# A change to a kernel

A Trainium2 kernel in Tile. Each change is traced through the code before it is run; then its result is given, and at the end why.

## The inputs

From the reference program:

~~~python
D_MODEL = 1024
BATCH = 1
SEQ = 512
DEPTH = 1
MIX_WIDTH = D_MODEL
CONV_WIDTH = MIX_WIDTH // 2
CONV_GROUPS = 8
CONV_K = 3
RET_WIDTH = MIX_WIDTH - CONV_WIDTH
RET_HEADS = 4
RET_HEAD_DIM = RET_WIDTH // RET_HEADS
RET_CHUNK = 128
ROPE_BASE = 10000.0
D_FF = 4 * D_MODEL
NORM_EPS = 1e-6
IN_COLS = 3 * CONV_WIDTH + 4 * RET_WIDTH
HEAD_DIM = 64
N_FOX_HEADS = 8
N_DSA_HEADS = 8
N_IDX_HEADS = 4
IDX_DIM = 64
TOPK_MAX = 256
Q_BLOCK = 128
N_BUCKETS = 32
MAX_DISTANCE = 128
D_FF_2 = 4 * D_MODEL
EPS = 1e-6
FOX_W = N_FOX_HEADS * HEAD_DIM
DSA_W = N_DSA_HEADS * HEAD_DIM
SPLIT_SIZES = [
    FOX_W, FOX_W, FOX_W,
    N_FOX_HEADS,
    DSA_W, DSA_W, DSA_W,
    N_IDX_HEADS * IDX_DIM,
    IDX_DIM,
    N_IDX_HEADS,
    D_MODEL, D_MODEL,
]
D_IN = int(sum(SPLIT_SIZES))
SPLIT_POINTS = [int(v) for v in np.cumsum(SPLIT_SIZES)[:-1]]
_drawn_inputs = setup_inputs
def setup_inputs(seed=0):
    out = dict(first_inputs(seed))
    for name, value in second_inputs(seed + 1).items():
        if name != "x":
            out[name + "_2"] = value
    return out
def setup_inputs(seed=0):
    import zlib
    import numpy as np
    out = dict(_drawn_inputs(seed))
    spreads = {}
    factors = {'ret_norm_g': 2.887,
     'g_norm1_2': 5.156,
     'b_forget_2': 7.234,
     'g_norm2_2': 3.928,
     'g_final_2': 2.906}
    for name, (base, spread) in spreads.items():
        noise = np.random.default_rng([zlib.crc32(name.encode()), seed]).standard_normal(out[name].shape)
        drawn = base * np.exp(spread * noise) if base else spread * noise
        out[name] = __import__('jax').numpy.asarray(drawn.astype(out[name].dtype))
    for name, factor in factors.items():
        out[name] = (out[name] * factor).astype(out[name].dtype)
    return out
~~~

## The kernel

This version passes the check below. Parts that the changes do not touch are left out, as marked.

~~~python
import numpy as np
import concourse.bass as bass
from concourse import mybir
F32 = mybir.dt.float32
F32R = mybir.dt.float32r
AF = mybir.ActivationFunctionType
OP = mybir.AluOpType
AX = mybir.AxisListType
S = 512
D = 1024
NT = S // 128
KT = D // 128
EPS = 1e-6
NEG = -1.0e30
LOWEST = -3.0e38
# ... lines 16 to 21 stand in the diff
for _n, _c in VECS:
    VOFF[_n] = _o
    _o += _c
NV = _o
def weight_groups():
    g = []
    def full(key, w, c0, n, r0=0):
        for j in range(n):
            g.append(((key, j), w, r0, 8, c0 + 256 * j, 256))
    full("rq", "w_in", 1536, 2)
    full("rk", "w_in", 2048, 2)
    full("rv", "w_in", 2560, 2)
    full("rg", "w_in", 3072, 2)
    for half in range(2):
        for key, c0 in (("cc", 512), ("ch", 1024), ("cb", 0)):
            g.append(((key, half), "w_in", 0, 8, c0 + 256 * half, 256))
    full("wo", "w_out", 0, 4)
    for up, down in (((0, 1), 0), ((2,), 1), ((3,), 2), ((), 3)):
        for c in up:
            full("up%d" % c, "w_up", 1024 * c, 4)
        full("dn%d" % down, "w_down", 0, 4, 1024 * down)
    full("qi", "w_in_2", 3080, 1)
    for j in range(2):
        g.append((("qf", j), "w_in_2", 0, 8, 256 * j, 256))
        g.append((("kf", j), "w_in_2", 0, 8, 512 + 256 * j, 256))
        g.append((("vf", j), "w_in_2", 0, 8, 1024 + 256 * j, 256))
    full("qd", "w_in_2", 1544, 2)
    full("kd", "w_in_2", 2056, 2)
    full("vd", "w_in_2", 2568, 2)
    full("gf", "w_in_2", 3404, 4)
    for j in range(2):
        g.append((("bf", j), "w_branch_fox_2", 0, 4, 512 * j, 512))
    full("gd", "w_in_2", 4428, 4)
    for j in range(2):
        g.append((("bd", j), "w_branch_dsa_2", 0, 4, 512 * j, 512))
    full("wo2", "w_out_2", 0, 4)
    for up, down in (((0, 1), 0), ((2,), 1), ((3,), 2), ((), 3)):
        for c in up:
            full("m%d" % c, "w_mlp1_2", 1024 * c, 4)
        for hf in range(2):
            for kk in range(2):
                g.append((("o%d" % down, 2 * hf + kk), "w_mlp2_2", 1024 * down + 512 * kk, 4, 512 * hf, 512))
# ... lines 64 to 66 left out
def laid_out(inp):
    f = {k: np.asarray(v) for k, v in inp.items()}
    out = {}
    x = f["x"].reshape(S, D)
    out["x_t"] = x.T.reshape(KT, 128, S).transpose(1, 0, 2)
    k = shape_constants()
    vecs = np.concatenate([f[n].reshape(-1, 128) for n, _ in VECS], 0).T
    out["consts"] = np.concatenate([vecs] + [k.pop(n) for n in ("k_ident", "k_mask", "k_ind")], 1)
    out.update(k)
    w = np.empty((len(GROUPS), 128, 2048), np.float32)
    for j, (_, name, r0, nk, c0, nc_) in enumerate(GROUPS):
        w[j] = f[name][r0:r0 + 128 * nk, c0:c0 + nc_].reshape(nk, 128, nc_).transpose(1, 0, 2).reshape(128, 2048)
    out["wts"] = w
    sm = np.zeros((8, 128, 128), np.float32)
    wi2 = f["w_in_2"].reshape(8, 128, -1)
    sm[:, :, 0:68] = wi2[:, :, 3336:3404]
    sm[:, :, 96:104] = wi2[:, :, 1536:1544]
    out["wsmall"] = sm.transpose(1, 0, 2)
# ... lines 85 to 88 left out
def shape_constants():
    half = 64
    inv = (1.0 / (10000.0 ** (np.arange(half) / half)).astype(np.float32)).astype(np.float32)
    ang = (np.arange(S, dtype=np.float32)[:, None] * inv[None, :]).astype(np.float32)
# ... lines 93 to 95 left out
    x = np.arange(S)[None, :] - np.arange(128)[:, None]
    dec = []
    for h in range(4):
        g = np.log(1.0 - 2.0 ** (-5.0 - h))
        dec.append(np.where(x >= 0, np.exp(g * np.maximum(x, 0)), 0.0) * 128 ** -0.5)
# ... lines 101 to 113 left out
def dap(ap, off, dims):
    return bass.AP(tensor=ap.tensor, offset=ap.offset + off, ap=dims)
class Kern:
# ... lines 117 to 122 left out
    def S8(self, shape, dt=F32, name="s8t"):
        return self.s8.tile(shape, dt, tag="s8", name=name)
    def act(self, nk, dt, name):
        aps = []
        for t0 in range(0, nk, 4):
            t = self.S8([128, min(4, nk - t0), S], dt, name)
            aps += [t[:, j, :] for j in range(min(4, nk - t0))]
        return aps
    def W5(self, name, dt=F32, n=S):
        return self.wk.tile([128, n], dt, tag="w5", name=name)
    def X4(self, name, n=D):
        return self.wk.tile([128, n], F32, tag="x4", bufs=3, name=name)
    def P(self, tag, name):
        return self.ps.tile([128, S], F32, tag=tag, bufs={"M": 3, "A": 2, "B": 2, "C": 1}[tag], name=name)
    def small(self, n, name):
        return self.sm.tile([128, n], F32, tag="sm", name=name)
# ... lines 139 to 146 left out
    def wdma(self, j):
# ... lines 148 to 150 left out
        if GROUPS[j][0] == ("qi", 0):
            raw = self.S8([128, nk, ncol], F32, "raw")
        else:
            raw = self.wp.tile([128, nk, ncol], F32, tag="raw", bufs=2, name="raw")
        self.nc.sync.dma_start(raw, self.I["wts"][j].rearrange("p (k c) -> p k c", k=nk))
        self.gdma[j] = raw
    def wsplit(self, j, part, parts=2, by_k=False):
# ... lines 158 to 163 left out
        if j not in self.gsplit:
            if GROUPS[j][0] in (("rq", 0), ("qi", 0), ("m0", 0), ("m0", 1)):
                hi, lo = (self.S8([128, nk, ncol], F32R, "wqi") for _ in range(2))
            else:
                hi = self.wp.tile([128, nk, ncol], F32R, tag="whi", bufs=2, name="whi")
                lo = self.wp.tile([128, nk, ncol], F32R, tag="wlo", bufs=2, name="wlo")
            self.gsplit[j] = (hi, lo, set())
        hi, lo, done = self.gsplit[j]
        if (part, parts) in done:
            return
        done.add((part, parts))
        if by_k:
            ks = slice(part * nk // parts, (part + 1) * nk // parts)
            a, b, c = raw[:, ks, :], hi[:, ks, :], lo[:, ks, :]
        else:
            cs = slice(part * ncol // parts, (part + 1) * ncol // parts)
# ... lines 180 to 191 left out
        mm(ps, lh, rh, start=start, stop=False)
        mm(ps, lh, rl, start=False, stop=False)
        mm(ps, ll, rh, start=False, stop=stop)
    def tiles_T(self, cols, xh, xl, ts=slice(0, S), ks=None, part=(True, True), pss=None):
# ... lines 196 to 198 left out
        if pss is None:
            pss = [self.P(self.banks.pop(0) if self.banks else "M" if j < 3 else "C", "mmps")[:, :n]
                   for j in range(len(cols))]
        for k in ks:
            for ps, (hi, lo, m) in zip(pss, cols):
                cs = slice(m * 128, (m + 1) * 128)
# ... lines 205 to 207 left out
    def tile_N(self, ps, hi, lo, i, xh, xl, k0=0, nk=8, start=True, stop=True):
        mm = self.nc.tensor.matmul
        ts = slice(i * 128, (i + 1) * 128)
# ... lines 211 to 260 left out
    def rstd(self, dst, ss, n, width, bias=EPS):
        ms = self.small(width, "ms")
        if isinstance(bias, float):
            self.nc.vector.tensor_scalar(ms, ss, 1.0 / n, bias, op0=OP.mult, op1=OP.add)
        else:
            self.nc.vector.scalar_tensor_tensor(ms, ss, 1.0 / n, bias, op0=OP.mult, op1=OP.add)
        self.nc.gpsimd.tensor_tensor(dst, ms, self.mhalf[:, :width], op=OP.pow)
    def colsum(self, ps1, sq, i):
        self.nc.tensor.matmul(ps1, sq[:, i * 128:(i + 1) * 128], self.ones[:, 0:1], start=True, stop=True)
    def hilo(self, hi, lo, src, scale=None):
        nc = self.nc
        if scale is None:
            nc.scalar.activation(hi, src, AF.Copy)
            nc.vector.tensor_tensor(lo, src, hi.bitcast(F32), op=OP.subtract)
        else:
            nc.scalar.mul(hi, src, scale)
            nc.vector.scalar_tensor_tensor(lo, src, scale, hi.bitcast(F32), op0=OP.mult, op1=OP.subtract)
    def bcast_cols(self, cols, tag, name):
        ps = self.P(tag, name)
        for i in range(cols.shape[1]):
            self.nc.tensor.transpose(ps[:, i * 128:(i + 1) * 128], cols[:, i:i + 1].to_broadcast([128, 128]),
                                     self.ident)
        return ps[:, :128 * cols.shape[1]]
    def norm_apply(self, items):
        nc = self.nc
        last = None
        for hi, lo, src, g, rB, shift in items:
            t = self.W5("na")[:, :src.shape[1]]
            nc.vector.scalar_tensor_tensor(t, src, g, rB, op0=OP.mult, op1=OP.mult)
            nc.scalar.activation(hi, t, AF.Identity, bias=shift)
# ... lines 291 to 295 left out
    def start(self):
# ... lines 297 to 303 left out
        if WARM:
            ps = self.P("A", "wu")
            for _ in range(WARM):
                nc.tensor.matmul(ps[:, :128], self.ones, self.ones, start=True, stop=True)
        C = cp.tile([128, NV + 258], F32, name="C")
        nc.gpsimd.dma_start(C, I["consts"])
        self.V, self.ident = C[:, :NV], C[:, NV:NV + 128]
        self.mask, self.ind = C[:, NV + 128:NV + 256], C[:, NV + 256:NV + 258]
        self.ht = [self.S8([128, 4, S], F32, "hT") for _ in range(2)]
        self.h = [self.ht[k // 4][:, k % 4, :] for k in range(KT)]
        raw, parts = [], []
        for g in range(2):
            raw.append(self.wp.tile([128, 8, 256], F32, tag="raw", bufs=2, name="raw"))
            parts.append(I["wts"][g].rearrange("p (k c) -> p k c", k=8))
            self.gdma[g] = raw[g]
        chunks = ((0, 1), (1, 2), (2, 4), (4, 6), (6, 8))
        for a, b in chunks:
            nc.sync.dma_start(raw[0][:, a:b, :], parts[0][:, a:b, :])
            nc.sync.dma_start(self.ht[a // 4][:, a % 4:a % 4 + b - a, :], I["x_t"][:, a:b, :])
            nc.sync.dma_start(raw[1][:, a:b, :], parts[1][:, a:b, :])
        self.rope = self.S8([128, 2, S], F32, "rope")
        nc.sync.dma_start(self.rope, I["k_rope"].rearrange("p (a s) -> p a s", a=2))
        ssq = self.W5("ssq1")
# ... lines 327 to 329 left out
        def square(k):
            if k == 0:
                nc.scalar.activation(ssq, self.h[k], AF.Square)
            else:
                sq = self.W5("sq1")
                nc.scalar.activation(sq, self.h[k], AF.Square)
                self.later(lambda: nc.vector.tensor_tensor(ssq, sq, ssq, op=OP.add))
        for a, b in chunks:
            for k in range(a, b):
                self.hilo(uh[k], ul[k], self.h[k], self.col("norm1_g", k))
# ... lines 340 to 356 left out
    def stats1(self, ssq):
        nc, cp = self.nc, self.cp
        self.rs, self.rsh = cp.tile([128, 4], F32, name="rs1"), cp.tile([128, 4], F32, name="rsh1")
        ps = self.P("A", "st1")
        for i in range(NT):
# ... lines 362 to 364 left out
    def spread_rstd1(self):
        nc = self.nc
        pb = self.bcast_cols(self.rs, "A", "rB")
        self.rB, self.rBB = self.W5("rB"), self.W5("rBB")
        for a in range(2):
            nc.vector.tensor_tensor(self.rope[:, a, :], pb, self.rope[:, a, :], op=OP.mult)
        nc.scalar.copy(self.rB, pb)
        nc.vector.tensor_tensor(self.rBB, self.rB, self.rB, op=OP.mult)
    def l1_inproj(self, pss0):
# ... lines 374 to 376 left out
        self.rv = self.S8([128, NT, S], F32, "rv")
        self.G = self.S8([128, NT, S], F32, "G")
        self.yh, self.yl = self.act(8, F32R, "yh"), self.act(8, F32R, "yl")
        self.dec = self.S8([128, 4, S], F32, "dec")
        prod, cv = {}, {}
        rg = {}
        def late_loads():
            nc.gpsimd.dma_start(self.dec, self.I["k_dec"].rearrange("p (h s) -> p h s", h=4))
            rg["b"] = self.W5("rgb")
            nc.gpsimd.dma_start(rg["b"], dap(self.I["ret_norm_g"], 0, [[0, 128], [1, S]]))
        def ev_rope(dst):
            def ev(m, ps):
                t1, t2 = self.W5("rp1"), self.W5("rp2")
                nc.scalar.copy(t2[0:64], ps[64:128])
                nc.scalar.copy(t2[64:128], ps[0:64])
                nc.vector.tensor_tensor(t1, ps, cosT, op=OP.mult)
                nc.vector.tensor_tensor(t2, t2, sinT, op=OP.mult)
                nc.vector.tensor_tensor(dst[m], t1, t2, op=OP.add)
# ... lines 395 to 402 left out
        def ev_g(g):
            def ev(b, ps):
                cs = slice(g * 256, (g + 1) * 256)
                for t in range(2):
                    i = 2 * b + t
                    p = ps[:, 256 * t:256 * t + 256]
                    w = self.W5("th", n=256)
                    nc.scalar.activation(w, p, AF.Tanh, scale=self.rsh[:, i:i + 1])
# ... lines 411 to 414 left out
        def ev_cc(j, ps):
            t = self.W5("cp", n=S + 2)
# ... lines 417 to 419 left out
        def ev_ch(j, ps):
            t = prod.pop(j)
            nc.vector.tensor_tensor(t[:, 2:], ps, t[:, 2:], op=OP.mult)
            c = self.W5("cv")
            nc.vector.tensor_scalar(c, t[:, 0:S], self.col("conv_w", j), None, op0=OP.mult)
            nc.vector.scalar_tensor_tensor(c, t[:, 1:S + 1], self.col("conv_w", 4 + j), c, op0=OP.mult, op1=OP.add)
            nc.vector.scalar_tensor_tensor(c, t[:, 2:S + 2], self.col("conv_w", 8 + j), c, op0=OP.mult, op1=OP.add)
# ... lines 427 to 429 left out
        def ev_cb(j, ps):
            y = cv[j]
            nc.vector.tensor_tensor(y, ps, y, op=OP.mult)
            csq[j] = self.W5("csq")
            nc.scalar.activation(csq[j], y, AF.Square)
        def conv_norm(j):
            y = cv.pop(j)
            sq = csq.pop(j)
            pst = self.P("A", "cst")
            for i in range(NT):
# ... lines 440 to 443 left out
            rw = self.W5("crw")
            nc.vector.tensor_copy(rw.rearrange("p (a b) -> p a b", a=8), rs.unsqueeze(2).to_broadcast([128, 8, 64]))
            yield
            pb = self.P("A", "cb")
            for i in range(NT):
                nc.tensor.transpose(pb[:, i * 128:(i + 1) * 128], rw[:, i * 128:(i + 1) * 128], self.ident)
            nc.vector.scalar_tensor_tensor(y, pb, self.col("conv_norm_g", j), y, op0=OP.mult, op1=OP.mult)
            self.hilo(self.yh[j], self.yl[j], y)
            yield
        def ret(h):
            pts = self.S8([128, 1280], F32, "rpt")
            offs, pss, o = [], [], 0
            for j in range(NT):
                w = S - 128 * j
                if j < 3:
                    pf, c = self.P("A" if j < 2 else "B", "rs"), 0
                else:
                    c = 256
                pss.append(pf[:, c:c + w])
                nc.tensor.matmul(pss[j], self.rk[h][:, 128 * j:128 * j + 128], self.rq[h][:, 128 * j:],
                                 start=True, stop=True)
                offs.append(o)
                o += w
            for j in range(NT):
                w = S - 128 * j
                nc.vector.tensor_tensor(pts[:, offs[j]:offs[j] + w], pss[j], self.dec[:, h, :w], op=OP.mult)
            yield
            po = self.P("C", "ro")
            for i in range(NT):
                for j in range(i + 1):
                    c = offs[j] + (i - j) * 128
                    nc.tensor.matmul(po[:, i * 128:(i + 1) * 128], pts[:, c:c + 128],
                                     self.rv[:, j, h * 128:(h + 1) * 128], start=(j == 0), stop=(j == i))
            osb, y = self.W5("ro_sb"), self.W5("ry")
            ss, rs = self.small(4, "rss"), self.small(4, "rrs")
            nc.scalar.activation(osb, po, AF.Square)
            nc.vector.tensor_reduce(ss, osb.rearrange("p (i e) -> p i e", i=NT), axis=AX.X, op=OP.add)
            self.rstd(rs, ss, 128, 4)
            yield
            for i in range(NT):
                cs = slice(i * 128, (i + 1) * 128)
                nc.vector.scalar_tensor_tensor(y[:, cs], po[:, cs], rs[:, i:i + 1],
                                               self.G[:, i, h * 128:(h + 1) * 128], op0=OP.mult, op1=OP.mult)
            yield
            pt = self.P("B", "ryT")
            for i in range(NT):
                nc.tensor.transpose(pt[:, i * 128:(i + 1) * 128], y[:, i * 128:(i + 1) * 128], self.ident)
            self.hilo(self.yh[4 + h], self.yl[4 + h], pt)
# ... lines 492 to 502 left out
        def plan(g, *slots):
            for n in slots:
                side.setdefault(n, []).append(lambda: next(g))
# ... lines 506 to 509 left out
        side.setdefault(5, []).append(late_loads)
        hi, lo = self.group(("rk", 0))
        evq, evk = ev_rope(self.rq), ev_rope(self.rk)
        k0 = self.tiles_T([(hi, lo, 0)], self.uh, self.ul, ks=[0, 1, 2], part=(True, False), pss=[self.P("B", "mmps")])
# ... lines 514 to 517 left out
        k1 = self.tiles_T([(hi, lo, 1)], self.uh, self.ul, pss=[self.P("B", "mmps")])
# ... lines 519 to 528 left out
    def ada_start(self):
        self.cB = self.X4("cB")
        self.nc.gpsimd.dma_start(self.cB, dap(self.I["c_2"], 0, [[0, 128], [1, D]]))
# ... lines 532 to 534 left out
    def ada_load(self, j):
        if j < 48:
            self.adaw[j] = self.X4("adaw")
            self.nc.gpsimd.dma_start(self.adaw[j], self.I["w_ada_t"][j])
    def ada_step(self):
# ... lines 540 to 544 left out
        w = self.adaw.pop(j)
        self.nc.vector.scalar_tensor_tensor(w, w, 1.0, self.cB, op0=OP.mult, op1=OP.mult,
                                            accum_out=self.adac[:, j:j + 1])
# ... lines 548 to 565 left out
    def l1_outproj(self, tails):
        nc = self.nc
        self.u2h, self.u2l = self.act(KT, F32R, "u2h"), self.act(KT, F32R, "u2l")
        self.ssq = self.W5("ssq")
        def ev(m, ps):
            h = self.h[m]
            nc.vector.tensor_tensor(h, ps, h, op=OP.add)
            self.hilo(self.u2h[m], self.u2l[m], h, self.col("norm2_g", m))
            if m == 0:
                nc.scalar.activation(self.ssq, h, AF.Square)
            else:
                sq = self.W5("sq")
# ... lines 578 to 583 left out
        p0 = self.tiles_T(c0, self.yh, self.yl, ks=early[:3], part=(True, False))
# ... lines 585 to 588 left out
        self.tiles_T(c0, self.yh, self.yl, ks=early[3:], part=(False, False), pss=p0)
# ... lines 590 to 592 left out
        self.tiles_T(c1, self.yh, self.yl, ks=early[:2], part=(True, False), pss=p1)
        for g in tails:
            next(g)
        self.tiles_T(c1, self.yh, self.yl, ks=early[2:4], part=(False, False), pss=p1)
        self.tiles_T(c0, self.yh, self.yl, ks=[2, 3], part=(False, True), pss=p0)
# ... lines 598 to 601 left out
        self.tiles_T(c1, self.yh, self.yl, ks=early[4:] + [2, 3], part=(False, True), pss=p1)
        self.pend = lambda: [ev(2 + m, p1[m]) for m in range(2)]
        for g in (2, 3):
            for u in self.units_T(("wo", g), self.yh, self.yl, ev, 2 * g):
                self.unit(u)
        self.dump("yT", self.yh)
    def l1_rstd2(self):
        nc = self.nc
        self.r2B = self.W5("r2B")
        ps = self.P("A", "r2ps")
        nc.tensor.matmul(ps, self.ones, self.ssq, start=True, stop=True)
        t = self.W5("r2t")
        nc.vector.tensor_scalar(t, ps, 1.0 / D, EPS, op0=OP.mult, op1=OP.add)
        nc.vector.reciprocal(self.r2B, t)
    def up_evac(self, hh, hl, by=None):
        nc = self.nc
        def ev(m, ps, ts=slice(0, S)):
            r = self.W5("relu")[:, :ts.stop - ts.start]
# ... lines 620 to 633 left out
    def l1_down(self, c, store, acc):
        nc = self.nc
        hh, hl = store[c]
        def ev(m, ps, ts=slice(0, S)):
            h = self.h[m]
            if c == 0:
                nc.scalar.copy(acc[m], ps)
# ... lines 641 to 649 left out
        if c == 3:
            self.sqs = self.S8([128, 2, S], F32, "sqs")
        ng = 2 if c == 3 else 4
        return [u for g in range(ng) for u in self.units_T(("dn%d" % c, g), hh, hl, ev, 2 * g)]
    def squares(self, m, h):
        nc = self.nc
        t = self.X4("sqn").rearrange("p (w c) -> p w c", w=2) if m else None
        d = t if m else self.sqs
        nc.scalar.activation(d[:, 0], h, AF.Square)
        nc.scalar.activation(d[:, 1], h, AF.Square, scale=self.col("final_norm_g", m))
        if m:
            self.later(lambda: nc.vector.tensor_tensor(self.sqs, t, self.sqs, op=OP.add))
    def l1_mlp(self):
# ... lines 663 to 678 left out
        for n, f in enumerate((lambda: up(0, skip=1), lambda: up(1), lambda: dn(0), lambda: up(2), lambda: dn(1),
                               lambda: up(3, by=self.r2B), lambda: dn(2), lambda: dn(3))):
            for j, u in enumerate(f()):
# ... lines 682 to 688 left out
                if n == 6 and j == 1:
                    self.wdma(GIDX["qi", 0])
                if n == 6 and j in (5, 7):
                    self.wsplit(GIDX["qi", 0], (j - 5) // 2)
                self.unit(u, fill=self.ada_step)
        self.hd3 = store[3]
    def boundary(self):
# ... lines 696 to 699 left out
        TS = [slice(0, 256), slice(256, 512)]
# ... lines 701 to 707 left out
        def ev(m, th):
            ts = TS[th]
            sq = self.W5("sqh").rearrange("p (w c) -> p w c", w=2)
# ... lines 711 to 713 left out
            nc.scalar.activation(sq[:, 1], h, AF.Square, scale=fg[:, m:m + 1])
            self.later(lambda: nc.vector.tensor_tensor(self.sqs[:, :, ts], sq, self.sqs[:, :, ts], op=OP.add))
        def stats(th):
            ps = self.P("A", "bst")
# ... lines 718 to 723 left out
            nc.vector.tensor_scalar(em, ps[:, 0:2], EPS / D, EPS * EPS, op0=OP.mult, op1=OP.add)
            self.rstd(r1[th], ps[:, 2:4], D, 2, bias=em)
            self.rstd(rf[th], ps[:, 0:2], D, 2)
        def spread(th):
            pb[th] = self.bcast_cols(r1[th], "B", "r1B")
        def apply(th, ks):
            ts = TS[th]
            self.norm_apply([(uh[k][:, ts], ul[k][:, ts], self.h[k][:, ts], self.cg1[:, k:k + 1], pb[th],
                              self.ada[:, k:k + 1]) for k in ks])
        def split(key):
            for p in range(2):
                self.wsplit(GIDX[key], p)
        self.group(("dn3", 2))
        for m in (4, 5):
            mm(m, 0)
        self.flush()
        split(("dn3", 3))
        ev(4, 0)
        ev(5, 0)
        self.wdma(GIDX["qf", 0])
        for m in (6, 7):
            mm(m, 0)
            ev(m, 0)
        self.later()
        mm(4, 1)
        stats(0)
        ev(4, 1)
        mm(5, 1)
        spread(0)
        ev(5, 1)
        apply(0, range(0, 4))
        mm(6, 1)
        ev(6, 1)
        apply(0, range(4, 5))
        mm(7, 1)
        ev(7, 1)
        self.later()
# ... lines 761 to 768 stand in the diff
                nc.scalar.copy(self.qi[:, m, TS[th]], pss[1 + m])
        p0 = self.tiles_T(cols, uh, ul, TS[0], ks=[0, 1, 2, 3], part=(True, False))
        stats(1)
        apply(0, range(7, 8))
        self.tiles_T(cols, uh, ul, TS[0], ks=[4, 5, 6], part=(False, False), pss=p0)
        spread(1)
        self.tiles_T(cols, uh, ul, TS[0], ks=[7], part=(False, True), pss=p0)
        apply(1, range(KT))
        first_evac(0, p0)
        p1 = self.tiles_T(cols, uh, ul, TS[1], pss=[self.P(t, "mmps")[:, :256] for t in "CAB"])
        split(("qf", 0))
        def rest():
            first_evac(1, p1)
            nc.vector.tensor_copy(self.kk[0:64], self.sf[0:64])
            nc.vector.tensor_copy(self.kk[64:128], self.sf[0:64])
        self.pend = rest
        self.rfs = rf
        self.dump("h2", self.h)
    def final_norm1(self):
        nc = self.nc
        pf = self.P("B", "rfBp")
        for th in range(2):
            for i in range(2):
                nc.tensor.transpose(pf[:, (2 * th + i) * 128:(2 * th + i + 1) * 128],
                                    self.rfs[th][:, i:i + 1].to_broadcast([128, 128]), self.ident)
        for k in range(KT):
            nc.vector.scalar_tensor_tensor(self.h[k], self.h[k], self.col("final_norm_g", k), pf,
                                           op0=OP.mult, op1=OP.mult)
            nc.gpsimd.dma_start(self.x1d[k], self.h[k])
            if k % 2:
                yield
        self.dump("x1", self.h)
    def l2_small_load(self):
        nc = self.nc
        t = self.S8([128, 2, 8, 128], F32R, "shi")
        self.shi, self.slo = t[:, 0], t[:, 1]
        r = self.X4("sraw").rearrange("p (k c) -> p k c", k=8)
# ... lines 806 to 808 left out
    def l2_forget(self):
        nc, I = self.nc, self.I
        sf = self.sf
        bf = self.bf
        R = slice(96, 104)
        z, a, m = self.W5("fz"), self.W5("fa"), self.W5("fm")
        nc.vector.tensor_scalar(z[R], sf[R], bf[R], None, op0=OP.add)
        nc.vector.tensor_scalar(m[R], z[R], 0.0, None, op0=OP.min)
        nc.scalar.activation(a[R], z[R], AF.Abs)
        nc.scalar.activation(a[R], a[R], AF.Exp, scale=-1.0)
        nc.scalar.activation(a[R], a[R], AF.Ln, bias=1.0)
        nc.vector.tensor_tensor(m[R], m[R], a[R], op=OP.subtract)
        fF = self.W5("fF")
        nc.gpsimd.memset(fF, 0.0)
        nc.vector.memset(z[R], 1.0)
        nc.vector.tensor_tensor_scan(fF[R], z[R], m[R], 0.0, op0=OP.mult, op1=OP.add)
        nc.vector.tensor_scalar(a[R], fF[R], -1.0, None, op0=OP.mult)
        nc.gpsimd.dma_start(self.fd, a[R])
        yield
        pw = self.P("A", "wiT")
        for i in range(NT):
            nc.tensor.transpose(pw[:, i * 128:(i + 1) * 128], sf[:, i * 128:(i + 1) * 128], self.ident)
        self.wi = self.l2.tile([128, NT, 4], F32, tag="wi", name="wi")
        nc.vector.tensor_scalar(self.wi, pw.rearrange("p (i c) -> p i c", i=NT)[:, :, 64:68], 0.5, None, op0=OP.mult)
        yield
        pF = self.P("A", "FT")
        for i in range(NT):
            nc.tensor.transpose(pF[:, i * 128:(i + 1) * 128], fF[:, i * 128:(i + 1) * 128], self.ident)
        self.Ft = self.l2.tile([128, NT, 8], F32, tag="Ft", name="Ft")
        nc.vector.tensor_copy(self.Ft, pF.rearrange("p (i c) -> p i c", i=NT)[:, :, 96:104])
        yield
    def bias_load(self):
# ... lines 841 to 843 left out
        self.oh = self.X4("oh", n=640)
        nc.gpsimd.dma_start(self.oh[0:32], I["k_onehot"])
        self.bf = self.l2.tile([128, 1], F32, tag="bf", name="bf")
        nc.gpsimd.dma_start(self.bf[96:104], dap(I["b_forget_2"], 0, [[1, 8], [1, 1]]))
    def bias_table(self):
        nc = self.nc
        t = self.X4("rbt", n=640)
        for c0, n in ((0, 512), (512, 128)):
            p = self.P("A", "rbp")
            nc.tensor.matmul(p[0:8, :n], self.rb, self.oh[0:32, c0:c0 + n], start=True, stop=True)
            nc.vector.tensor_copy(t[0:8, c0:c0 + n], p[0:8, :n])
        nc.gpsimd.dma_start(self.bd, t[0:8])
    def l2_select(self):
        nc = self.nc
        self.sel = self.S8([128, 3, S], F32, "sel")
        for i in (3, 2, 1):
            W = 128 * (i + 1)
            isc = self.W5("isc")
            for hd in range(4):
                R = slice(64 * (hd % 2), 64 * (hd % 2) + 64)
                ps = self.P("A", "ips")
                nc.tensor.matmul(ps[:, :W], self.qi[R, hd // 2, i * 128:(i + 1) * 128], self.kk[R, :W],
                                 start=True, stop=True)
                r = self.W5("ir")
                nc.scalar.activation(r[:, :W], ps[:, :W], AF.Relu, scale=0.125)
                if hd == 0:
                    nc.vector.tensor_scalar(isc[:, :W], r[:, :W], self.wi[:, i, 0:1], None, op0=OP.mult)
                else:
                    nc.vector.scalar_tensor_tensor(isc[:, :W], r[:, :W], self.wi[:, i, hd:hd + 1], isc[:, :W],
                                                   op0=OP.mult, op1=OP.add)
                yield
            nc.vector.tensor_tensor(isc[:, W - 128:W], isc[:, W - 128:W], self.mask, op=OP.add)
            wkt = self.W5("topk")
            src = isc
            for r in range(16):
                m8 = self.sm.tile([128, 8], F32, tag="m8", bufs=2, name="m8")
                nc.vector.max(m8, src[:, :W])
                nc.vector.match_replace(wkt[:, :W], m8, src[:, :W], LOWEST)
                src = wkt
                yield
            s = self.sel[:, i - 1, :W]
            nc.vector.tensor_tensor(s, isc[:, :W], wkt[:, :W], op=OP.is_gt)
            nc.vector.tensor_scalar(s, s, -NEG, NEG, op0=OP.mult, op1=OP.add)
            yield
    def heads(self, kind, order):
        nc = self.nc
        units = []
        q, k = self.act(4, F32, "q" + kind), self.act(4, F32, "k" + kind)
        v = self.S8([128, NT, S], F32, "v" + kind)
        self.qkv[kind] = (q, k, v)
        def evq(m, ps):
            nc.scalar.mul(q[m], ps, 0.125)
        def evk(m, ps):
            nc.scalar.copy(k[m], ps)
        def evv(g):
            return lambda b, ps: nc.scalar.copy(v[:, 2 * b:2 * b + 2, g * 256:(g + 1) * 256],
                                                ps.rearrange("p (t c) -> p t c", t=2))
        for o in order:
            g = int(o[1])
            if o[0] == "v":
                units += self.units_N(("v" + kind, g), self.uh, self.ul, evv(g))
            else:
                units += self.units_T((o[0] + kind, g), self.uh, self.ul, evq if o[0] == "q" else evk, 2 * g)
        return units
    def gate_units(self, kind):
        g = self.gates[kind] = self.act(KT, F32, "g" + kind)
        ev = lambda m, ps: self.nc.scalar.activation(g[m], ps, AF.Tanh, scale=0.5)
        return [u for j in range(4) for u in self.units_T(("g" + kind, j), self.uh, self.ul, ev, 2 * j)]
    def yacts(self, kind):
        self.y[kind] = (self.act(4, F32R, "y%sh" % kind), self.act(4, F32R, "y%sl" % kind))
    def l2_mix(self):
        nc = self.nc
        units = self.heads("f", ["q0", "k0", "v0", "q1", "k1", "v1"])
        units += self.heads("d", ["q0", "q1", "k0", "k1", "v0", "v1"])
        units += self.gate_units("f")
        self.yacts("f")
        def ev_bf(m, ps):
            g = self.gates["f"][m]
            nc.vector.scalar_tensor_tensor(g, g, 1.0, ps, op0=OP.add, op1=OP.mult)
        for j in range(2):
            units += self.units_T(("bf", j), *self.y["f"], ev_bf, 4 * j)
        units += self.gate_units("d")
        self.yacts("d")
        at = Attention(self)
        fn, fg, sel = self.final_norm1(), self.l2_forget(), self.l2_select()
        step = lambda g, n: sum(1 for _ in zip(range(n), g))
        n0, credit, selecting = 6, 0.0, True
# ... lines 931 to 937 stand in the diff
            def front(n=n, tick=tick):
                if n in (1, 4):
                    step(fg, 1)
                if tick:
                    at.front()
            def fill(n=n, tick=tick):
                nonlocal selecting
                if n == 0:
                    step(fg, 1)
                if n == n0 - 3:
                    at.bias(0)
                if n < 4:
# ... lines 950 to 956 stand in the diff
        self.flush()
        while not at.done():
            at.front()
            at.chain_a()
            at.chain_b()
    def l2_merge(self):
        nc = self.nc
        self.mh, self.ml = self.act(KT, F32R, "mh"), self.act(KT, F32R, "ml")
        self.x2 = self.act(KT, F32, "x2")
        def ev(m, ps):
            t = self.W5("br")
            nc.vector.scalar_tensor_tensor(t, self.gates["d"][m], 1.0, ps, op0=OP.add, op1=OP.mult)
            nc.vector.tensor_tensor(t, t, self.gates["f"][m], op=OP.add)
            self.hilo(self.mh[m], self.ml[m], t)
        k = 0
        self.banks = list("AABBMMMCAA")
        for j in range(2):
            for u in self.units_T(("bd", j), *self.y["d"], ev, 4 * j):
                self.unit(u)
                nc.gpsimd.dma_start(self.x2[k], self.x1d[k])
                k += 1
    def l2_wout(self):
        nc = self.nc
        self.sqc = self.W5("sqc")
        TS = [slice(0, 256), slice(256, 512)]
        pss, r, pb = {}, {}, {}
        def ev(m, ps):
            x = self.x2[m]
            nc.vector.scalar_tensor_tensor(x, ps, self.gh[:, m:m + 1], x, op0=OP.mult, op1=OP.add)
            if m == 0:
                nc.scalar.activation(self.sqc, x, AF.Square)
            else:
                s = self.W5("sq2")
                nc.scalar.activation(s, x, AF.Square)
                self.later(lambda: nc.vector.tensor_tensor(self.sqc, s, self.sqc, op=OP.add))
        def evh(m, th):
            ts = TS[th]
            x = self.x2[m][:, ts]
            q = self.W5("sqh")[:, :256]
# ... lines 996 to 1003 left out
        def stats(th):
            ps = self.P("A", "nst")
# ... lines 1006 to 1009 left out
        def spread(th):
            pb[th] = self.bcast_cols(r[th], "B", "r2Bp")
# ... lines 1012 to 1084 left out
    def x2_natural(self):
        nc = self.nc
        self.x2n = [self.S8([128, 2, D], F32, "x2n") for _ in range(2)]
        for i in range(NT):
            for hf in range(2):
                ps = self.P("AB"[hf], "x2T")
                for j in range(4):
                    nc.tensor.transpose(ps[:, j * 128:(j + 1) * 128], self.x2[4 * hf + j][:, i * 128:(i + 1) * 128],
                                        self.ident)
                nc.scalar.copy(self.x2n[i // 2][:, i % 2, hf * 512:(hf + 1) * 512], ps)
            yield
        self.gB = self.S8([128, 2, D], F32, "gB")
        nc.gpsimd.dma_start(self.gB[:, 1, :], dap(self.I["g_final_2"], 0, [[0, 128], [1, D]]))
        for hf in range(2):
            nc.scalar.copy(self.gB[:, 0, hf * 512:(hf + 1) * 512],
                           self.bcast_cols(self.ada[:, 40 + 4 * hf:44 + 4 * hf], "AB"[hf], "g2p"))
        yield
    def l2_down(self, c, store):
# ... lines 1103 to 1108 left out
        for hf in range(2):
            cs = slice(hf * 512, (hf + 1) * 512)
            pss = {}
            def make(kk, i, hf=hf, cs=cs, pss=pss):
                key = ("o%d" % c, 2 * hf + kk)
                halves = last and hf == 1 and i == NT - 1
                def residual(ps, cs, acc):
                    n = cs.stop - cs.start
                    t = self.W5("dt")[:, :n]
# ... lines 1118 to 1120 left out
                    if last:
                        nc.scalar.activation(t, x, AF.Square, accum_out=self.ssf[:, acc:acc + 1])
                def ev():
                    if kk == 0 or halves:
# ... lines 1125 to 1130 left out
                def mm():
                    hi, lo = self.group(key)
                    if kk == 0:
                        pss[i] = [self.P(t, "dn")[:, :256] for t in "MC"] if halves else self.P("AB"[i // 2], "dn")
                    if not halves:
                        self.tile_N(pss[i], hi, lo, i, hh, hl, 4 * kk, 4, start=(kk == 0), stop=(kk == 1))
                        return ev
                    for b in range(2):
                        bs = slice(256 * b, 256 * b + 256)
                        self.tile_N(pss[i][b], hi[:, :, bs], lo[:, :, bs], i, hh, hl, 4 * kk, 4, start=(kk == 0),
                                    stop=(kk == 1))
                        if kk == 1:
# ... lines 1143 to 1146 left out
                            residual(pss[i][b], slice(cs.start + 256 * b, cs.start + 256 * b + 256), 3 * i + 1 + b)
# ... lines 1148 to 1150 left out
            units += [make(kk, i) for kk in range(2) for i in range(NT)]
        return units
    def scaled(self, i, part):
# ... lines 1154 to 1158 left out
        final = i == NT - 1
# ... lines 1160 to 1164 left out
            nc.vector.scalar_tensor_tensor(base, ss[:, 1:2], 1.0 / D, base, op0=OP.mult, op1=OP.add)
            nc.vector.tensor_tensor(x[:, 512:768], x[:, 512:768], g[:, 512:768], op=OP.mult)
            return
        ms, r = self.small(1, "ms"), self.small(1, "fr")
        nc.vector.scalar_tensor_tensor(ms, ss[:, part:part + 1], 1.0 / D, base, op0=OP.mult, op1=OP.add)
        nc.gpsimd.tensor_tensor(r, ms, self.mhalf[:, 0:1], op=OP.pow)
        of = self.out.rearrange("b s d -> (b s) d")[i * 128:(i + 1) * 128, :]
        if final:
            nc.vector.tensor_tensor(x[:, 768:], x[:, 768:], g[:, 768:], op=OP.mult)
            nc.vector.tensor_scalar(x[:, 512:], x[:, 512:], r, None, op0=OP.mult)
            nc.sync.dma_start(of[:, 512:], x[:, 512:])
            nc.scalar.mul(x[:, :512], x[:, :512], r)
            nc.scalar.dma_start(of[:, :512], x[:, :512])
            return
        (nc.vector if i == NT - 2 else nc.gpsimd).tensor_tensor(x[:, 512:], x[:, 512:], g[:, 512:], op=OP.mult)
        def end():
            nc.vector.tensor_scalar(x[:, 512:], x[:, 512:], r, None, op0=OP.mult)
            nc.scalar.mul(x[:, :512], x[:, :512], r)
            nc.sync.dma_start(of, x)
        self.later(end)
    def l2_mlp(self, store):
        up = lambda c, **k: self.mlp_up("m%d", c, self.uh, self.ul, store, **k)
        dn = lambda c: self.l2_down(c, store)
        xn = self.x2_natural()
        for n, f in enumerate((lambda: up(0, skip=2), lambda: up(1), lambda: dn(0), lambda: up(2), lambda: dn(1),
                               lambda: up(3), lambda: dn(2), lambda: dn(3))):
            for j, u in enumerate(f()):
                if n == 0 and j < 4:
                    next(xn)
                if n == 1 and j == 0:
                    next(xn)
                self.unit(u)
        self.flush()
    def build(self, upto=99):
        tc = self.tc
        from contextlib import ExitStack
        with ExitStack() as st:
            P = lambda name, bufs, **kw: st.enter_context(tc.tile_pool(name=name, bufs=bufs, **kw))
# ... lines 1203 to 1209 stand in the diff
            self.x1d = [dr.tile([128, S], F32, name="x1d%d" % k) for k in range(KT)]
            self.fd = dr.tile([8, S], F32, name="fd")
            self.bd = dr.tile([8, 640], F32, name="bd")
            self.ps = P("ps", 1, space=bass.MemoryType.PSUM)
            st.enter_context(tc.manual_schedule())
            p0 = self.start()
            tails = self.l1_inproj(p0)
            if upto < 1:
                return
            self.l1_outproj(tails)
            self.l1_mlp()
            self.boundary()
            if upto < 3:
                return
            self.l2_mix()
            self.l2_merge()
            store = self.l2_wout()
            if upto < 4:
                return
            self.l2_mlp(store)
# ... lines 1230 to 1264 stand in the diff
            else:
                m = K.mask if i == 0 else K.sel[:, i - 1, :W]
                nc.vector.tensor_tensor(d, bh[:, W - 1::-1], m, op=OP.add)
    def front(self):
        nc, K, n = self.nc, self.K, self.n
# ... lines 1270 to 1285 stand in the diff
            po = K.P("C", "po")
            for j in range(NT):
                for par in range(2):
                    h = 2 * a + par
                    nc.tensor.matmul(po[64 * par:64 * par + 64, j * 128:], v[:, j, h * 64:(h + 1) * 64],
# ... lines 1291 to 1342 stand in the diff
        "final_norm_g", "c_2", "w_ada_2", "b_ada_2", "g_norm1_2", "w_in_2", "b_forget_2", "rel_bias_2",
        "w_branch_fox_2", "w_branch_dsa_2", "w_out_2", "g_norm2_2", "w_mlp1_2", "w_mlp2_2", "g_final_2"]
def kernel(**inputs):
    import concourse.bacc as bacc
    import concourse.tile as tile
    from concourse.bass_utils import run_bass_kernel_spmd
    nc = bacc.Bacc("TRN2", target_bir_lowering=False, num_devices=1)
    arrays = laid_out({n: inputs[n] for n in _INS})
    I = {n: nc.dram_tensor(n, a.shape, mybir.dt.from_np(a.dtype), kind="ExternalInput").ap()
         for n, a in arrays.items()}
    out = nc.dram_tensor("out_0", N_OUT, F32, kind="ExternalOutput").ap()
    with tile.TileContext(nc) as tc:
        Kern(nc, tc, I, out).build()
    r = run_bass_kernel_spmd(nc, [arrays], core_ids=[0])
    return r.results[0]["out_0"]
~~~

## The check

Each version is built for the chip and then run in the instruction-level simulator with its race detector on. The run must end, and the outputs must be finite and agree with the reference within bounds. A version can fail by a data race, a semaphore race, a deadlock, NaN or inf, wrong values, a read of memory that it has not written, or a refusal by the build. The simulator fills memory that was never written with NaN and refuses most reads of bytes that still belong to an earlier tile. Tile gives a tile its slot at its first write; tiles of one tag take their slots in the order in which the code first writes them, while other ready work may be reordered; a deadlock over slots is found when the kernel is built.

## Change 1, to the kernel above

~~~diff
--- before.py
+++ after.py
@@ -16,6 +16,7 @@
 N_OUT = (1, S, D)
 LAG = 3
 WARM = 10
+RATE = (0.55, 0.8)
 VECS = [("norm1_g", 8), ("conv_w", 12), ("conv_norm_g", 4), ("norm2_g", 8), ("final_norm_g", 8),
         ("g_norm1_2", 8), ("g_norm2_2", 8), ("b_ada_2", 48)]
 VOFF, _o = {}, 0
@@ -761,8 +762,9 @@
         apply(0, range(5, 7))
         qg = self.gsplit[GIDX["qi", 0]]
         cols = [(self.shi, self.slo, 0), (qg[0], qg[1], 0), (qg[0], qg[1], 1)]
-        self.qi = self.S8([128, 2, S], F32, "qi")
-        self.kk, self.sf = self.W5("kk"), self.W5("sf")
+        qi = self.S8([128, 3, S], F32, "qi")
+        self.qi, self.kk = qi[:, 0:2], qi[:, 2]
+        self.sf = self.W5("sf")
         def first_evac(th, pss):
             nc.scalar.copy(self.sf[:, TS[th]], pss[0])
             for m in range(2):
@@ -931,7 +933,7 @@
         for n, u in enumerate(units):
             tick = False
             if n >= n0:
-                credit += (0.5 if u[2] else 1.0) * (0.7 if selecting else 1.0)
+                credit += (0.5 if u[2] else 1.0) * (RATE[0] if selecting else RATE[1])
                 if credit >= 0.99:
                     credit -= 1.0
                     tick = True
@@ -950,7 +952,7 @@
                     step(fn, 1)
                 if n >= 1 and selecting:
                     selecting = step(sel, 2 if n < 4 or tick else 3) > 0
-                if selecting and at.n == 15:
+                if selecting and at.n == 11:
                     step(sel, 1000)
                     selecting = False
             self.unit(u, front, fill=fill, chain=at if tick else None)
@@ -1203,7 +1205,7 @@
             self.cp = P("const", 1)
             self.s8 = P("s8", 16)
             self.wp = P("wts", 1)
-            self.wk = P("work", 7)
+            self.wk = P("work", 8)
             self.sm = P("small", 8)
             self.l2 = P("l2", 1)
             dr = P("dram", 1, space=bass.MemoryType.DRAM)
@@ -1230,35 +1232,39 @@
 class Attention:
     def __init__(self, K):
         self.K, self.nc = K, K.nc
-        self.ticks = [(kind, h, ii) for kind in "fd" for h in range(8) for ii in ((3, 0), (2, 1))]
+        self.ticks = [(kind, a, ii) for kind in "fd" for a in range(4) for ii in ((3,), (2,), (1, 0))]
         self.n = 0
         self.lg, self.bh, self.PT, self.qk = {}, {}, {}, {}
         self.pv_at, self.yev = {}, None
     def done(self):
         return self.n > len(self.ticks) + 1
     def bias(self, t):
-        if t >= len(self.ticks) or t % 2:
+        if t >= len(self.ticks) or t % 3:
             return
-        kind, h, _ = self.ticks[t]
-        bh = self.K.W5("bh")
-        if kind == "f":
-            self.nc.sync.dma_start(bh, dap(self.K.fd, h * S, [[0, 128], [1, S]]))
-        else:
-            self.nc.sync.dma_start(bh, dap(self.K.bd, h * 640, [[1, 128], [1, S]]))
-        self.bh[t // 2] = bh
+        kind, a, _ = self.ticks[t]
+        for h in (2 * a, 2 * a + 1):
+            bh = self.bh[kind, h] = self.K.W5("bh")
+            if kind == "f":
+                self.nc.sync.dma_start(bh, dap(self.K.fd, h * S, [[0, 128], [1, S]]))
+            else:
+                self.nc.sync.dma_start(bh, dap(self.K.bd, h * 640, [[1, 128], [1, S]]))
+    def parts(self, t):
+        _, a, ii = self.ticks[t]
+        r = []
+        for par in range(2):
+            o = 0
+            for i in ii:
+                r.append((2 * a + par, i, S * par + o, o, 128 * (i + 1)))
+                o += 128 * (i + 1)
+        return r
     def prep(self, t):
         if t >= len(self.ticks):
             return
         nc, K = self.nc, self.K
-        kind, h, ii = self.ticks[t]
-        bh = self.bh[t // 2]
-        lg = K.X4("lg", n=640)
-        self.lg[t] = lg
-        o = 0
-        for i in ii:
-            W = 128 * (i + 1)
-            d = lg[:, o:o + W]
-            o += W
+        kind = self.ticks[t][0]
+        lg = self.lg[t] = K.X4("lg")
+        for h, i, o, _, W in self.parts(t):
+            d, bh = lg[:, o:o + W], self.bh[kind, h]
             if kind == "f":
                 nc.scalar.activation(d, bh[:, :W], AF.Identity, bias=K.Ft[:, i, h:h + 1])
                 nc.gpsimd.tensor_tensor(d[:, W - 128:], d[:, W - 128:], K.mask, op=OP.add)
@@ -1270,16 +1276,17 @@
         if n == 0:
             self.prep(0)
         if n < len(self.ticks):
-            kind, h, ii = self.ticks[n]
+            kind, a, ii = self.ticks[n]
             q, k, _ = K.qkv[kind]
-            R = slice(64 * (h % 2), 64 * (h % 2) + 64)
-            self.qk[n] = []
+            self.qk[n] = [K.P("A", "qk") for _ in range(2)]
+            o = 0
             for i in ii:
                 W = 128 * (i + 1)
-                ps = K.P("A", "qk")
-                nc.tensor.matmul(ps[:, :W], q[h // 2][R, i * 128:(i + 1) * 128], k[h // 2][R, :W],
-                                 start=True, stop=True)
-                self.qk[n].append(ps)
+                for par in range(2):
+                    R = slice(64 * par, 64 * par + 64)
+                    nc.tensor.matmul(self.qk[n][par][:, o:o + W], q[a][R, i * 128:(i + 1) * 128], k[a][R, :W],
+                                     start=True, stop=True)
+                o += W
         if n - 2 in self.pv_at:
             kind, a = self.pv_at.pop(n - 2)
             v = K.qkv[kind][2]
@@ -1291,52 +1298,48 @@
                                      self.PT[kind, h][:, j, j * 128:], start=(j == 0), stop=(j == NT - 1),
                                      skip_group_check=True)
             yh, yl = K.y[kind]
-            self.yev = lambda: K.hilo(yh[a], yl[a], po)
+            self.yev = lambda a=a: K.hilo(yh[a], yl[a], po)
         self.tev = []
         if 0 <= n - 1 < len(self.ticks):
-            kind, h, ii = self.ticks[n - 1]
+            kind, a, ii = self.ticks[n - 1]
             lg = self.lg.pop(n - 1)
-            if (kind, h) not in self.PT:
-                self.PT[kind, h] = K.S8([128, NT, S], F32, "PT")
-            o = 0
-            for i in ii:
-                pt = K.P("B", "ptT")
+            if ii[0] == 3:
+                for h in (2 * a, 2 * a + 1):
+                    self.PT[kind, h] = K.S8([128, NT, S], F32, "PT")
+            pts = [K.P("B", "ptT") for _ in range(2)]
+            for h, i, o, b, W in self.parts(n - 1):
+                pt = pts[h % 2]
                 for j in range(i + 1):
-                    nc.tensor.transpose(pt[:, j * 128:(j + 1) * 128], lg[:, o + j * 128:o + (j + 1) * 128], K.ident)
-                o += 128 * (i + 1)
+                    nc.tensor.transpose(pt[:, b + j * 128:b + (j + 1) * 128], lg[:, o + j * 128:o + (j + 1) * 128],
+                                        K.ident)
                 self.tev.append((self.PT[kind, h][:, 0:i + 1, i * 128:(i + 1) * 128],
-                                 pt[:, :128 * (i + 1)].rearrange("p (j c) -> p j c", c=128)))
-            if h % 2 and ii[0] == 2:
-                self.pv_at[n - 1] = (kind, h // 2)
+                                 pt[:, b:b + W].rearrange("p (j c) -> p j c", c=128)))
+            if ii[0] == 1:
+                self.pv_at[n - 1] = (kind, a)
     def chain_a(self):
         nc, K, n = self.nc, self.K, self.n
-        self.bias(n + 2)
-        parts = []
+        self.now = []
         if n < len(self.ticks):
-            lg = self.lg[n]
-            o = 0
-            for i, ps in zip(self.ticks[n][2], self.qk.pop(n)):
-                W = 128 * (i + 1)
-                st = K.sm.tile([128, 4], F32, tag="st", bufs=6, name="st")
-                parts.append((lg[:, o:o + W], ps[:, :W], st))
-                o += W
-        for d, ps, st in parts:
-            nc.vector.tensor_tensor_reduce(out=d, in0=ps, in1=d, op0=OP.add, op1=OP.max, scale=1.0, scalar=LOWEST,
+            lg, qk = self.lg[n], self.qk.pop(n)
+            for h, i, o, b, W in self.parts(n):
+                st = K.sm.tile([128, 4], F32, tag="st", bufs=8, name="st")
+                self.now.append((lg[:, o:o + W], qk[h % 2][:, b:b + W], st))
+        for d, ps, st in self.now:
+            nc.vector.tensor_tensor_reduce(out=d, in0=ps, in1=d, op0=OP.add, op1=OP.min, scale=-1.0, scalar=-LOWEST,
                                            accum_out=st[:, 0:1])
-            nc.vector.tensor_scalar(st[:, 1:2], st[:, 0:1], -1.0, None, op0=OP.mult)
-        for d, ps, st in parts:
-            nc.scalar.activation(d, d, AF.Exp, bias=st[:, 1:2], accum_out=st[:, 2:3])
-        self.parts = parts
+        for d, ps, st in self.now:
+            nc.scalar.activation(d, d, AF.Exp, bias=st[:, 0:1], scale=-1.0, accum_out=st[:, 1:2])
     def chain_b(self):
-        nc, K, n, parts = self.nc, self.K, self.n, self.parts
+        nc, K, n = self.nc, self.K, self.n
         for j, (dst, src) in enumerate(self.tev):
-            (nc.scalar.copy if j == 0 else nc.vector.tensor_copy)(dst, src)
+            (nc.scalar.copy if j % 2 == 0 else nc.vector.tensor_copy)(dst, src)
         if self.yev:
             self.yev()
             self.yev = None
-        for d, ps, st in parts:
-            nc.vector.reciprocal(st[:, 3:4], st[:, 2:3])
-            nc.vector.tensor_scalar(d, d, st[:, 3:4], None, op0=OP.mult)
+        for d, ps, st in self.now:
+            nc.vector.reciprocal(st[:, 2:3], st[:, 1:2])
+            nc.vector.tensor_scalar(d, d, st[:, 2:3], None, op0=OP.mult)
+        self.bias(n + 2)
         self.prep(n + 1)
         self.n += 1
 _INS = ["x", "norm1_g", "w_in", "conv_w", "conv_norm_g", "ret_norm_g", "w_out", "norm2_g", "w_up", "w_down",
~~~

### Trace

1. The hunks in order.
 - `RATE = (0.55, 0.8)` replaces the credit factors 0.7 and 1.0.
 - `qi` becomes `[128, 3, S]` in tag "s8", and `kk` becomes `qi[:, 2]`, leaving tag "w5".
 - The credit line uses RATE.
 - The forced end of the selection moves from `at.n == 15` to 11.
 - Pool "work" goes from 7 to 8 buffers.
 - `Attention`: ticks become (kind, pair, ii) with ii in (3,), (2,), (1, 0). `bias` loads two `bh`. `parts` gives offsets. `lg` is 1024 wide (tag "x4").
 - `front`: two "A" banks, one per head; two PT at ii[0]==3; two "B" banks.
 - `chain_a`: negated reduction with `op1=OP.min`, `st` bufs 8. `chain_b`: copies alternate engines, and `bias(n + 2)` moves here.

2. `kk`. The s8 slot is 4*512*4 = 8192 B and the new tile is 6144 B, so it fits. Writers: `nc.scalar.copy(self.qi[:, m, TS[th]], ...)` for planes 0 and 1 in both halves, and `nc.vector.tensor_copy(self.kk[0:64], self.sf[0:64])` with its twin for 64:128. All 128 partitions of plane 2 are written. `l2_select` reads `self.kk[R, :W]` beside `self.qi[R, hd // 2, ...]`; both start on the same partition. This closes on the two `tensor_copy` lines.

3. Space. In bytes: s8 16*8192 = 131072; raw, whi and lo 2*8192 each = 49152; w5 8 slots of 514*4 = 2056, padded to 2080, = 16640; x4 3*4096 = 12288. The sum is 209152. The Trainium skill's SBUF page gives about 208 KiB usable, which leaves about 3,700. Seen small tiles: C (104+258)*4 = 1448, `ones` 512 if 128 wide, ada and adac about 192 each, st 8*32 = 256, m8 64, sm about 256, wi, Ft and bf about 224: near 3.2 KB. Some constant tiles stand in left-out lines, so the sum cannot be closed exactly. It appears to fit narrowly.

4. Ticks by hand, assuming the 256-column groups give two units each: qkv f is units 0-11, d 12-23, gates f 24-31, bf 32-39 (half weight), gates d 40-47. From n=6 with 0.55, ticks fall at n = 7, 9, 11, 13, 15, 16, 18, 20, 22, 24, 25 (the credit there is 1.00 ≥ 0.99). Eleven ticks leave at.n = 11.
 Is the selection complete before `prep(12)`? The generator yields 3*(4+16+1) = 63 times. Steps taken are 6 by n=3, then 11*2 + 11*3 = 55 through n=25, total 61. In the fill of n=25 two remain after them and `at.n == 11` closes it. `prep(12)` comes in `chain_b` of tick 11 at n=27. So `sel` is written first.

5. Is `y["f"]` complete before the bf units? Pair 3 of f has ticks 9 to 11; `pv_at[11]` is set in front(12) and popped in front(13), and `yev` runs in that tick. With rate 0.8 from n=26: ticks at 27 (11), 28 (12), 29 (13), 30 (14). Unit 29 precedes unit 32. The margin is two whole units. The order inside `unit` is left out, but both calls lie within unit 29.
 End: bf ticks 15, 16, 17, 18, then the gd units reach tick 24; the while loop runs n=25 and pops `pv_at[23]`; `self.n > len(self.ticks) + 1` holds at 26. No pair is lost.

6. Does s8 deadlock? PT for pair a+1 is created in front(3a+4), after the pv matmuls of pair a popped in that same front, so two PT slots suffice.
 At n=25: uh/ul 4, sel 1, f 3, d 3, y f 2, gates f 1, PT 2 = 16. The second gates slot comes with unit 28, after qk of tick 11 at n=27 released q f and k f.
 At unit 34 (tick 16): 4 + sel 1 + d 3 + gf 2 + yf 2 + PT 2 + yd 2 = 16, with v f released by front(13). Gates d are first written after the last bf matmul released y f. `qi` is last read at about n=19, before v d is evacuated. The count reaches 16 and does not exceed it.

7. w5. `bias(t)` loads two `bh` at chain_b of t-2 while `prep(t-1)` still needs the old two: 4 live. With `isc`, `topk` and `ir` that is 7 of 8. `sf` and `fF` are finished by the `l2_forget` steps at n=1 and n=4, before the first bh pair at bias(3). So the eighth slot is spare.
 x4: `lg[n]` and `lg[n+1]` are live, two of three. `st` needs at most 4 per tick of 8. These close.

8. `bh` timing: bias(0) at n=3, bias(3) in chain_b of n=1, always before the prep of that tick. `prep(n + 1)` for n+1 = 3 comes in n=2. `Ft` is made at n=4, tick 0 at n=7. Writers precede readers.

9. PSUM for qk. `for par in range(2)` alternates row tiles 0-63 and 64-127 into separate tiles `self.qk[n][par]`. The PSUM page warns that different row tiles must not write one bank at once; here each row tile has its own bank. For ii = (1, 0), i=1 fills columns 0:256 and i=0 256:384, each with start and stop. The second start clears bits, not data, and nothing accumulates. "A" needs two tiles per tick, as the old two-block tick did, so the order against `ips` is not worse.

10. `tev` for (1, 0): parts give head0 i1, head0 i0, head1 i1, head1 i0, so `j % 2` puts ScalarE and VectorE on one "B" bank. Could they collide? Tile orders same-bank accesses of two engines within a tensor, and both ranges belong to the same tile `pt`. The transposes and copies are likewise tracked. This closes. Coverage of PT: block (j, i) for i ≥ j is written from i = 3, 2, 1, 0, and `PT[:, j, j*128:]` reads exactly those.

11. Arithmetic. The reduction gives out = -(qk + bias) and the minimum of it, which is -max, seeded by 3e38. `AF.Exp` with scale -1.0 and that bias gives exp(x - max), by the affine that the ScalarE page states. A masked 1e30 turns into exp(-1e30) = 0. The sum in `st[:, 1:2]` feeds the reciprocal. This needs the scale to act before the reduction; the Trainium skill does not say, but the old call with scale 1.0 and a `scalar` seed fits that reading. ScalarE waits for the VectorE accumulator through Tile's tracked write of `st`.

12. Closures: `lambda a=a` binds the pv pair before `a` is rebound by the n-1 tick; `po`, `yh` and `yl` are not rebound. `lg` offsets `S * par + o` end at 1024, inside the tile.

13. Weighing. No fault was reached. The riskiest access is the negated reduction with `op1=OP.min, scale=-1.0`, closed by the matching `scale=-1.0` in the Exp. The remaining doubts are the narrow space total and the exactly full s8 tag. The forecast is that it passes.

Verdict before the run: it passes the check (chance of passing: 77 in 100).

### Result

The version passed the check.

## Why change 1 passed

A near version read memory that it had not written, or went out of bounds:

~~~text
RuntimeError: Attempt to read data for sbuf tensor ydh_4591 (id: 448) accessed memory that's potentially conflicting with
  - PT_6547 (line 125, 
~~~

From that version to this one:

~~~diff
--- before.py
+++ after.py
@@ -17,5 +17,5 @@
 LAG = 3
 WARM = 10
-RATE = (0.52, 0.8)
+RATE = (0.55, 0.8)
 VECS = [("norm1_g", 8), ("conv_w", 12), ("conv_norm_g", 4), ("norm2_g", 8), ("final_norm_g", 8),
         ("g_norm1_2", 8), ("g_norm2_2", 8), ("b_ada_2", 48)]
@@ -1299,5 +1299,5 @@
                                      skip_group_check=True)
             yh, yl = K.y[kind]
-            self.yev = lambda: K.hilo(yh[a], yl[a], po)
+            self.yev = lambda a=a: K.hilo(yh[a], yl[a], po)
         self.tev = []
         if 0 <= n - 1 < len(self.ticks):
@@ -1326,9 +1326,8 @@
                 self.now.append((lg[:, o:o + W], qk[h % 2][:, b:b + W], st))
         for d, ps, st in self.now:
-            nc.vector.tensor_tensor_reduce(out=d, in0=ps, in1=d, op0=OP.add, op1=OP.max, scale=1.0, scalar=LOWEST,
+            nc.vector.tensor_tensor_reduce(out=d, in0=ps, in1=d, op0=OP.add, op1=OP.min, scale=-1.0, scalar=-LOWEST,
                                            accum_out=st[:, 0:1])
-            nc.vector.tensor_scalar(st[:, 1:2], st[:, 0:1], -1.0, None, op0=OP.mult)
         for d, ps, st in self.now:
-            nc.scalar.activation(d, d, AF.Exp, bias=st[:, 1:2], accum_out=st[:, 2:3])
+            nc.scalar.activation(d, d, AF.Exp, bias=st[:, 0:1], scale=-1.0, accum_out=st[:, 1:2])
     def chain_b(self):
         nc, K, n = self.nc, self.K, self.n
@@ -1339,6 +1338,6 @@
             self.yev = None
         for d, ps, st in self.now:
-            nc.vector.reciprocal(st[:, 3:4], st[:, 2:3])
-            nc.vector.tensor_scalar(d, d, st[:, 3:4], None, op0=OP.mult)
+            nc.vector.reciprocal(st[:, 2:3], st[:, 1:2])
+            nc.vector.tensor_scalar(d, d, st[:, 2:3], None, op0=OP.mult)
         self.bias(n + 2)
         self.prep(n + 1)
~~~

The riskiest place is the deferred store `self.yev = lambda a=a: K.hilo(yh[a], yl[a], po)`. In the same call of `front`, `kind, a, ii = self.ticks[n - 1]` rebinds `a` before `chain_b` runs the lambda. The default argument fixes the pair at creation.

The near version has `lambda:` without it. Pair a ends at tick 3a+2, and `front` pops it at n = 3a+4, where `ticks[n - 1]` already belongs to the next pair. Its planes therefore shift: f pairs 0, 1, 2, 3 go to planes 1, 2, 3, 0, all written but permuted. For d, pairs 0, 1, 2 go to 1, 2, 3; at n = 25 the guard `0 <= n - 1 < len(self.ticks)` is false, so pair 3 keeps plane 3. Plane 0 of `ydh` and `ydl` is never written, and the "bd" units read it. The slot still holds an earlier `PT`, which is what the message names for `ydh`.

The rule is Python's late binding, from the code; the refused read is the checker's. The other three hunks do not decide which `ydh` plane is written: RATE moves only the tick times and the selection steps that depend on them, and the softmax hunks keep the same result.

The older passing kernel used the late-bound lambda safely: its `front` unpacked `kind, h, ii` and left `a` alone.

On a chip. No chip run of this version is shown, and a pass in the simulator leaves that open.

The trace in hindsight. The deciding step was 12, which names both the rebinding and `a=a`. Step 7 has one false claim: "before the first bh pair at bias(3)". The first pair is `at.bias(0)` at unit n0 - 3 = 3, as step 8 itself says, while `fF` is last read by the `l2_forget` step at unit 4. There `fF`, two `bh`, `isc` and `topk` make 5 of 8 slots, so nothing breaks; `topk` is first written at unit 3 (selection step 5), after the last read of `ir` at unit 2, so the 7 of 8 in step 7, which counts both, is an overcount on the safe side. The ticks (11 through unit 25), the 61 of 63 selection steps and the 209152 bytes recount correctly. Steps 3, 4 and 5 lean on left-out lines: constant tiles, units per group and order inside `unit`. The pass settles, for the checker, the space doubt, the full "s8" tag and the scale-before-reduction reading of step 11.

To carry over. When a regrouped loop makes a later statement of the same function reassign a variable that a deferred lambda reads, check that the lambda binds it at creation, and list which planes get written, the last trip included.
